# A change to a kernel

A Trainium2 kernel in raw Bass for eight cores. Each change is traced through the code before it is run; then its result is given, and at the end why.

## The inputs

From the reference program:

~~~python
D_MODEL = 1024
BATCH = 4
SEQ = 4096
DEPTH = 1
HEAD_DIM = 64
HEADS_PER_GROUP = D_MODEL // 128
ATT_GROUPS = ((128, 1), (512, 4), (2048, 16))
N_ATT_GROUPS = len(ATT_GROUPS)
N_ATT_HEADS = N_ATT_GROUPS * HEADS_PER_GROUP
ATT_WIDTH = N_ATT_HEADS * HEAD_DIM
ATT_OUT_WIDTH = HEADS_PER_GROUP * HEAD_DIM
ROT_DIM = HEAD_DIM // 4
ROPE_THETA = 500000.0
Q_BLOCK = 128
POOL_WINDOWS = (2, 4, 8, 16)
POOL_GROUPS = len(POOL_WINDOWS)
POOL_GROUP_WIDTH = D_MODEL // 8
POOL_WIDTH = POOL_GROUPS * POOL_GROUP_WIDTH
IN_WIDTH = 3 * ATT_WIDTH + POOL_WIDTH + 2 * D_MODEL
D_FF = -(-8 * D_MODEL // (3 * 256)) * 256
NORM_EPS = 1e-6
kernel_name = "hybrid_dilated_attn_pool_gated_block"
def setup_inputs(seed: int = 0) -> dict:
    key = jax.random.key(seed)
    ks = jax.random.split(key, 16)
    f32 = jnp.float32
    def dense(k, shape, fan_in):
        return jax.random.normal(k, shape, f32) * (fan_in ** -0.5)
    def gain(k, shape):
        return jnp.ones(shape, f32) + 0.02 * jax.random.normal(k, shape, f32)
    return {
        "x": jax.random.normal(ks[0], (BATCH, SEQ, D_MODEL), f32),
        "norm_mix": gain(ks[1], (DEPTH, D_MODEL)),
        "w_in": dense(ks[2], (DEPTH, D_MODEL, IN_WIDTH), D_MODEL),
        "w_pool_group": dense(ks[3], (DEPTH, POOL_GROUPS, POOL_GROUP_WIDTH, POOL_GROUP_WIDTH), POOL_GROUP_WIDTH),
        "pool_scale": gain(ks[4], (DEPTH, POOL_WIDTH)),
        "w_att_branch": dense(ks[5], (DEPTH, ATT_OUT_WIDTH, D_MODEL), ATT_OUT_WIDTH),
        "w_pool_branch": dense(ks[6], (DEPTH, POOL_WIDTH, D_MODEL), POOL_WIDTH),
        "w_out": dense(ks[7], (DEPTH, D_MODEL, D_MODEL), D_MODEL),
        "norm_ffn": gain(ks[8], (DEPTH, D_MODEL)),
        "w_ffn_gate": dense(ks[9], (DEPTH, D_MODEL, D_FF), D_MODEL),
        "w_ffn_up": dense(ks[10], (DEPTH, D_MODEL, D_FF), D_MODEL),
        "w_ffn_down": dense(ks[11], (DEPTH, D_FF, D_MODEL), D_FF),
        "norm_final": gain(ks[12], (D_MODEL,)),
    }
~~~

## The kernel

This version passes the check below. Parts that the changes do not touch are left out, as marked.

~~~python
import numpy as np
import concourse.bass as bass
import concourse.mybir as mybir
from concourse.bass_utils import run_bass_kernel_spmd
from contextlib import ExitStack
from dataclasses import dataclass, field
F32 = mybir.dt.float32
BF16 = mybir.dt.bfloat16
ALU = mybir.AluOpType
AF = mybir.ActivationFunctionType
D = 1024
S = 4096
NT = 2048
DFF = 2816
NJ = 22
EPS = 1e-6
GROUPS = ((128, 1), (512, 4), (2048, 16))
NBLK = (17, 20, 32)
BASE = 16512
UT_H, UT_O, ATT = 0, 8192, 16384
CST, MSK, ONE = 20480, 20608, 21120
A0 = 21248
QK_OFF = (A0, A0 + 3744, A0 + 7968)
V_OFF = (A0 + 2112, A0 + 6048, A0 + 11040)
ACC = A0 + 14112
WP = A0 + 18208
PT = A0 + 21280
RP, RPS, RT1, RT2 = A0 + 22816, A0 + 23584, A0 + 24352, A0 + 24736
TABO = A0 + 25120
NTMP = A0 + 28864
WP2 = A0 + 29888
POOLT = (WP2, A0 + 2048, A0 + 1024, A0)
MERGED, HT4, HT5 = A0 + 3744, A0 + 11936, A0 + 18208
SIG, M12, RING = ACC, ACC + 2048, (TABO, TABO + 2208)
WO = (A0 + 3072, A0 + 24352, A0 + 26656, A0 + 28864, A0 + 29376, A0 + 30912, A0 + 31424, MSK)
ACTT, RS2 = 8192, 19456
FT, SQ2 = ACC, A0
WGU = (TABO, A0 + 3744, A0 + 5792)
WD = (A0 + 7840, A0 + 28192)
SIL = A0 + 10656
OST = (A0 + 27168, A0 + 27680, A0 + 2048, A0 + 2560)
LQK = (4224, 4608, 6144)
TOFF = (0, 2112, 4416)
PIECES = ((2048, 512), (2560, 512), (3072, 512), (3584, 512), (1536, 512), (1024, 512), (512, 512), (0, 512))
LAG, TURN = 15, 5
ADDS = dict(
    one=dict(one=1), vones=dict(vones=1),
    sqa=dict(sq_a=1), sqd=dict(sq_d=1), norm=dict(filled=1, root=2, u=8),
    qk=dict(filled=1, out_a=1), va=dict(filled=1, out_a=1), vd=dict(filled=1, out_d=1),
    gather=dict(rin=32, rps=80), turn=dict(rt=3), back=dict(rout=16, rope=32),
# ... lines 51 to 58 left out
EMPTIED = dict(norm=("root", 1), qk=("out_a", 0), va=("out_a", 0), vd=("out_d", 0), scores=("exp", 0), acc=("acc", 0),
               zhalo=("out_a", 0), z=("out_a", 0), poolmm=("out_a", 0), tanh=("out_a", 0), yp=("out_d", 0),
               light=("gm", 1), yA=("gm", 2), yP=("gm", 1), out=("ht", 0), root2=("root2", 1), down=("ht", 0),
               sil=("sil", 0), actt=("actt", 0))
@dataclass(eq=False)
class Item:
    kind: str
    u: int = 0
    m: int = 0
    c: int = 0
    k: int = 0
    n: int = 512
    part: str = ""
    banks: tuple = ()
    held: tuple = ()
    ref: object = None
    src: object = None
    after: object = None
    at: dict = field(default_factory=dict)
class Plan:
    def __init__(self):
        self.order, self.count = [], dict.fromkeys((s for a in ADDS.values() for s in a), 0)
        self.stood = [None] * 8
        self.nbank, self.nbanks = 0, 4
        self.steps = [(u, s) for u in range(12) for s in range(8)]
        self.ready = [None] * 12
        self.n_item, self.since, self.need, self.even = 0, 0, 1, None
        self.nstep = 0
        self.pend, self.norm_q, self.turns, self.to_gather = [], [], [], []
        self.due = False
        self.marks = {}
        self.ht_at, self.sqf_at, self.sqo_at, self.ft_at, self.fin_at = {}, [None] * 2, [None] * 2, [None] * 2, [None] * 2
        self.tanh_at, self.yp_at, self.branch_at, self.edge_at, self.root_at = {}, {}, {}, {}, [None] * 2
        self.front()
        self.units()
        self.merge_front()
        self.merge()
        self.project()
        self.ffn(0, self.norm_parts(2))
        self.down(0)
        self.ffn(1, self.norm_parts(0))
        self.down_last()
    def put(self, kind, banks=(), **kw):
        it = Item(kind, banks=tuple(banks), **kw)
        it.held = tuple(self.stood[b] for b in it.banks if self.stood[b] is not None)
        for sem, k in ADDS.get(kind, {}).items():
            self.count[sem] += k
        it.at = {**self.count, **self.marks}
        for b in it.banks:
            self.stood[b] = (kind, it)
        self.order.append(it)
        return it
    def emptied_by(self, it, kind, by):
        for b in it.banks:
            if self.stood[b] is not None and self.stood[b][1] is it:
                self.stood[b] = (kind, by)
    def take(self):
        b = 4 + self.nbank % self.nbanks
        self.nbank += 1
        return (b,)
    def tile(self, u, typ, m, part="own", src=None):
        return lambda: self.put("qk", self.take(), u=u, c=typ, m=m, part=part, src=self.source(src))
    def vtile(self, u, blocks, src=None, on_act=False):
        def emit():
            on_dve = u < 2 and not on_act
            it = self.put("vd" if on_dve else "va", self.take(), u=u, ref=blocks, src=self.source(src))
            self.marks["v_d" if on_dve else "v_a", u] = self.count["out_d" if on_dve else "out_a"]
            return it
        return emit
    def source(self, src):
        return self.normed[src] if isinstance(src, int) else src
    def halo(self, u, m=0, src=None):
        return self.tile(u, 1, m, "halo", src)
    def unit_items(self, u):
        items = [self.tile(u, typ, m) for typ in range(2) for m in range(4)]
        items += [self.halo(u, m) for m in range(4 if u % 3 == 2 else 1)]
        blocks = v_blocks(u % 3)
        return items + [self.vtile(u, blocks[b:b + 4]) for b in range(0, len(blocks), 4)], len(items)
    def pair_mode(self, on):
        self.nbanks, self.nbank = 2 if on else 4, 0
    def finish_due(self):
        if self.due and self.norm_q:
            self.put_div()
        self.due = False
    def put_div(self):
        sp, c = self.norm_q.pop(0)
        self.put("div", u=sp, c=c)
    def scores(self, u, s, k=0):
        it = self.put("scores", (0, 1) if k == 0 else (6, 7), u=u, m=s, k=k, c=self.nstep % 3)
        self.nstep += 1
        self.pend.append(it)
    def weighted(self):
        sc = self.pend.pop(0)
        s = sc.m
        self.put("wsum", () if s % 2 else (2, 3), u=sc.u, m=s, ref=sc)
        if s % 2:
            acc = self.put("acc", u=sc.u, m=s // 2)
            self.stood[2] = self.stood[3] = ("acc", acc)
            if sc.u % 3 == 2 and s == 7:
                self.norm_q += [(sc.u // 3, c) for c in range(4)]
    def do_step(self):
        self.finish_due()
        if self.nbanks == 2:
            while self.pend:
                self.weighted()
# ... lines 164 to 166 left out
        else:
            if len(self.pend) > 1:
                self.weighted()
            u, s = self.steps.pop(0)
            self.scores(u, s)
            self.since, self.need = 0, 1 + s % 2 if self.even is None else self.even
        self.due = True
    def turn(self):
        _, u, j = self.turns.pop(0)
        self.put("turn", u=u, m=j)
        if j == 3:
            self.put("back", u=u)
    def finish_turns(self):
        while self.turns:
            self.turn()
    def run(self, item, u_done=None):
        it = item()
        self.n_item += 1
        if u_done is not None:
            self.to_gather.append(u_done)
        if self.to_gather and not self.turns:
            v = self.to_gather.pop(0)
            self.put("gather", u=v)
            self.turns += [(self.n_item + TURN + j, v, j) for j in range(4)]
            self.ready[v] = self.n_item + (LAG if v else 13)
        if self.turns and self.turns[0][0] <= self.n_item:
            self.turn()
        self.since += 1
        if self.since == 2:
            self.finish_due()
        if self.since >= self.need and self.steps:
            r = self.ready[self.steps[0][0]]
            if r is not None and r <= self.n_item:
                if self.steps[0] == (0, 0):
                    self.pair_mode(True)
                self.do_step()
        return it
    def retire(self, u):
        while self.steps and self.steps[0][0] <= u:
            self.do_step()
        while self.pend and self.pend[0].u <= u:
            self.weighted()
    def squares(self, i, c0=0, c1=8, half=-1):
        out = []
        for c in range(c0, c1):
            on_dve = c % 2 if half >= 0 else c in (3, 7)
            out.append(self.put("sqd" if on_dve else "sqa", m=i, c=c, k=half))
        return out
    def norm(self, i, sq, half=-1):
        self.normed[i] = self.put("norm", self.take(), m=i, k=half, ref=sq, after=self.normed[i - 2] if i > 1 else None)
        if i == 5:
            self.marks["u5"] = self.count["u"]
        return self.normed[i]
    def front(self):
        self.normed = [None] * 8
        self.put("one")
        self.put("wp", u=0)
        self.put("vones", u=0)
        self.put("vones", u=1)
        for i in range(3):
            for k in range(2):
                self.put("x", m=i, k=k)
        self.put("wp", u=1)
        b0, b1, b2 = v_blocks(0), v_blocks(1), v_blocks(2)
        sq = {}
        def half_items(h, src):
            return [self.tile(0, typ, h, "half", src) for typ in range(2)] + [self.vtile(0, b0[2 * h:2 * h + 2], src)]
        def of(u, m):
            return [self.tile(u, 0, m, src=m), self.tile(u, 1, m, src=m),
                    self.vtile(u, b0[4 * m:4 * m + 4] if u == 0 else b1[m:16:4], m, u == 0)]
        def norm(i):
            self.norm(i, sq[i])
            if i < 5:
                for k in range(2):
                    self.put("x", m=i + 3, k=k)
            if i < 7:
                sq[i + 1] = self.squares(i + 1)
        self.put("table")
        h0 = self.norm(0, self.squares(0, half=0), 0)
        half1 = self.squares(0, half=1)
        a = half_items(0, h0)
        self.run(a[0])
        h1 = self.norm(0, half1, 1)
        for k in range(2):
            self.put("x", m=3, k=k)
        sq[1] = self.squares(1)
        for item in a[1:] + half_items(1, h1):
            self.run(item)
        norm(1)
        for item in of(1, 0):
            self.run(item)
        norm(2)
        self.put("wp", u=2)
        for item in of(0, 1) + of(1, 1):
            self.run(item)
        norm(3)
        self.put("tab", u=0)
        for item in of(0, 2) + of(1, 2):
            self.run(item)
        norm(4)
        self.put("msk")
        for item in of(0, 3) + of(1, 3):
            self.run(item)
        norm(5)
        self.put("tab", u=1)
        self.run(self.halo(0, 0, 4), 0)
        self.run(self.vtile(0, b0[16:17], 4))
        norm(6)
        norm(7)
        self.put("vones", u=2)
        self.run(self.halo(1, 0, 4), 1)
        self.run(self.vtile(1, b1[16:20], 4))
        self.put("wp", u=3)
        self.put("tab", u=2)
        far = [self.tile(2, typ, m) for typ in range(2) for m in range(4)]
        far += [self.halo(2, m, 7 - m) for m in (3, 2, 1, 0)]
        for k, item in enumerate(far):
            self.run(item, 2 if k == 11 else None)
            if k == 5:
                self.put("wp", u=4)
        for k in range(0, 32, 4):
            self.run(self.vtile(2, b2[k:k + 4]))
        self.put("wp", u=5)
    def units(self):
        for u in range(3, 11):
            self.retire(u - 3)
            items, nqk = self.unit_items(u)
            for k, item in enumerate(items):
                self.run(item, u if k == nqk - 1 else None)
            if u + 3 < 12:
                self.put("wp", u=u + 3)
            if u == 9:
                for gz in range(3):
                    self.put("zw", c=gz)
            if u == 10:
                self.put("zw", c=3)
                self.put("wpg")
    def pooled(self, z):
        while any(p.m == z.m for p in self.b1_pend):
            self.pool_mm()
        k = z.c + 2 + (2 if z.m == 0 else 0)
        self.count["pool"] += k
        p = self.put("pool", c=z.c, m=z.m, n=k, ref=z, after=self.pre_at.get(z.m))
        self.b1_pend.append(p)
        self.pooled_at[z.c, z.m] = p
    def pool_mm(self):
        p = self.b1_pend.pop(0)
        self.pre_at[p.m] = self.put("poolmm", self.take(), c=p.c, m=p.m, ref=p)
        self.marks["poolt"] = self.count["out_a"]
    def z_item(self, gz, tg):
        def emit():
            if len(self.b1_pend) > 2:
                self.pool_mm()
            it = self.put("z", self.take(), c=gz, m=tg, after=self.edge_at.get(gz))
            if tg < 3:
                self.edge_at[gz] = self.put("zedge", c=gz, m=tg, ref=it)
            self.late.append(it)
            return it
        return emit
    def tanh(self, g):
        self.tanh_at[g.m, g.k] = self.put("tanh", m=g.m, k=g.k, ref=g)
        self.emptied_by(g, "tanh", self.tanh_at[g.m, g.k])
    def gate_item(self, n, held=None):
        def emit():
            g = self.put("gate", self.take(), m=n // 2, k=n % 2)
            if held is None:
                self.tanh(g)
            else:
                held.append(g)
            return g
        return emit
    def yp_item(self, it, bank=None):
        def emit():
            self.yp_at[it] = self.put("yp", (bank,) if bank else self.take(), m=it)
        return emit
    def merge_front(self):
        self.retire(8)
        items, nqk = self.unit_items(11)
        for item in items[8:12] + items[16:20]:
            self.run(item)
        self.finish_turns()
        self.pair_mode(False)
        self.put("zhalo", self.take())
        self.late, self.b1_pend, self.pooled_at, self.pre_at = [], [], {}, {}
# ... lines 351 to 353 left out
        self.put("pb", c=0)
        own, vown = items[0:8], items[12:16]
        for item in own[0:4]:
            self.run(item)
        self.retire(9)
        z = [self.z_item(gz, tg) for gz in (3, 2, 1, 0) for tg in range(4)]
# ... lines 360 to 365 left out
        for k, item in enumerate(mix):
# ... lines 367 to 393 left out
        for it in range(4):
            self.yp_item(it)()
        self.put("pb", c=2)
    def gates(self, it):
        s = it % 2
        gs = [self.put("gate", (4 * s + k,), m=it, k=k) for k in range(2)]
        for g in gs:
            self.tanh(g)
    def branches(self, it):
        s = it % 2
        b = self.branch_at[it] = self.put("branches", (4 * s + 2, 4 * s + 3), m=it)
        self.stood[4 * s + 2], self.stood[4 * s + 3] = ("yA", b), ("yP", b)
# ... lines 406 to 409 left out
        for item in g[8:10]:
            item()
        for it in range(32):
# ... lines 413 to 448 left out
    def sumsq(self, c, m, n, k, end=7):
        self.put("sumsq", c=c, m=m, n=n, k=k, ref=self.ht_at[c, m], after=self.sqf_at[c % 2] if c else None)
        if c:
            add = self.sqf_at[c % 2] = self.put("addsq", c=c, m=m, n=n, k=k, part="end" if c == end else "",
                                                after=self.sqo_at[k])
            if c == end:
                self.summed_at = add
# ... lines 456 to 477 left out
    def mean(self, k, bank):
        self.stat_at = self.sqo_at[k] = self.put("mean", (bank,), k=k, src=self.summed_at)
    def root2(self, k):
        m = self.stat[k] if self.stat else self.stat_at
        self.root_at[k] = self.put("root2", k=k, ref=m, after=self.ft_at[k])
        self.emptied_by(m, "root2", self.root_at[k])
    def put_ft(self, m, c):
        self.ft_at[m % 2] = self.put("ft", m=m, c=c, ref=self.root_at[m % 2])
    stat = None
    def norm_parts(self, tg0):
        self.stat = [None, None]
        def squares(tg, c):
            for x_ in (c, c + 1):
                self.sumsq(x_, tg0 + tg, 512, tg)
        def sums(tg):
            self.mean(tg, 4 + tg)
            self.stat[tg] = self.stat_at
        return [x_ for tg in range(2) for x_ in [lambda tg=tg, c=c: squares(tg, c) for c in range(0, 8, 2)]
                + [lambda tg=tg: sums(tg)]]
# ... lines 497 to 524 left out
    def down_last(self):
# ... lines 526 to 534 left out
        def fin():
            dc, t0, n, r = fin_q.pop(0)
            self.fin_at[r.k] = self.put("fin", c=dc, m=t0, n=n, ref=r, k=fk[0])
            fk[0] += 1
        def roots(pi, t0, n):
            m = self.sqo_at[0] = self.put("mean2", (pi % 2,), k=pi, n=n, src=self.summed_at)
            r = self.put("root2", k=pi % 2, n=n, ref=m, src=self.fin_at[pi % 2])
            self.emptied_by(m, "root2", r)
            if pi < 3:
                fin_q.extend((dc, t0, n, r) for dc in range(8))
            return r
        n_, due = 2, None
        for pi, (t0, n) in enumerate(((1024, 512), (1536, 256), (1792, 128), (1920, 128))):
            for dc in range(8):
# ... lines 549 to 556 left out
                if dc == 1 and due:
                    roots(*due)
                for _ in range(min(2 if pi in (0, 3) else 1, len(fin_q))):
                    fin()
            due = (pi, t0, n)
# ... lines 562 to 567 left out
    def __init__(self, eng):
        self.eng, self.met = eng, {}
    def wait_ge(self, sem, value):
        if value > self.met.get(id(sem), 0):
            self.met[id(sem)] = value
            self.eng.wait_ge(sem, value)
def held_value(held):
    kind, it = held
    sem, early = EMPTIED[kind]
    return sem, it.at[sem] - early
class Memory:
    def __init__(self, nc, es):
        self.nc, self.es, self.nview = nc, es, 0
        def dram(name, shape, dt=F32, kind="ExternalInput"):
            return nc.dram_tensor(name, list(shape), dt, kind=kind).ap()
        self.x, self.w_in = dram("x", [128, 8 * 4096]), dram("w_in", [128, 8 * 7168])
        self.tab, self.cst, self.msk = dram("tab", [128, 7488]), dram("cst", [128, 128]), dram("msk", [128, 1024])
        self.wpg, self.wab, self.wpb = dram("wpg", [128, 512]), dram("wab", [128, 4 * D]), dram("wpb", [128, 4 * D])
        self.wout, self.wgu, self.wd = dram("wout", [128, 8 * D]), dram("wgu", [128, 16 * DFF]), dram("wd", [128, 8 * DFF])
        self.oT = dram("oT", [D, NT], kind="ExternalOutput")
        self.rin, self.rout = (dram(n, [2, 32 * 6144], BF16, "Internal") for n in ("rin", "rout"))
        ps_s = es.enter_context(nc.psum_tensor("ps_s", [128, 1024], F32))
        ps_o = es.enter_context(nc.psum_tensor("ps_o", [128, 1024], F32))
        ps_p = es.enter_context(nc.psum_tensor("ps_p", [128, 2048], F32))
        self.ps_score = (ps_s[:, :], ps_p[:, 1024:2048])
        self.ps_o = ps_o[:, :]
        self.bank = [p[:, 512 * i:512 * i + 512] for p, n in ((ps_s, 2), (ps_o, 2), (ps_p, 4)) for i in range(n)]
        f32, bf = self.f32, self.bf
        self.uth, self.uto = (bf(n, o, 16384).rearrange("p (c t) -> p c t", c=8) for n, o in (("uth", UT_H), ("uto", UT_O)))
        self.att = bf("att", ATT, 8192).rearrange("p (c t) -> p c t", c=4)
        self.cstv, self.mskv, self.onev, self.tabv = f32("cst_s", CST, 128), bf("msk_s", MSK, 1024), bf("one_s", ONE, 128), \
            bf("tab_s", TABO, 7488)
        self.wpv = [bf("wp", o, 3072).rearrange("p (c n) -> p c n", c=8) for o in (WP, WP + 1536, WP2)]
        xbuf = [f32("xs", o, 4096) for o in (ATT, ACC, QK_OFF[2])]
        self.piece = [xbuf[i].rearrange("p (c t) -> p c t", c=8) for i in (0, 1, 2, 0, 1, 2, 0, 1)]
        self.half = [xbuf[0][:, 2048 * h:2048 * h + 2048].rearrange("p (c t) -> p c t", c=8) for h in range(2)]
        self.rsv = [f32("rs", NTMP + 512 * j, 512) for j in range(2)]
        self.qk = [bf("qk", QK_OFF[g], LQK[g]) for g in range(3)]
        self.vs = [bf("v", V_OFF[g], NBLK[g] * 192).rearrange("p (b k) -> p b k", k=192) for g in range(3)]
        self.acc2 = f32("acc", ACC, 4096).rearrange("p (e t) -> p e t", e=2)
        self.pts = [bf("pt", PT + 512 * i, 1024) for i in range(3)]
        self.rp, self.rps, self.rt1, self.rt2 = bf("rp", RP, 1536), bf("rps", RPS, 1536), f32("rt", RT1, 384), f32("rt", RT2, 384)
        self.ntm = [f32("ntm", NTMP + 512 * i, 512) for i in range(2)]
        self.zw = [bf("zw", WP + 512 * gz, 1024).rearrange("p (c n) -> p c n", c=8) for gz in range(4)]
        self.wpgv = bf("wpgs", WP + 2048, 512)
        self.zbuf = [[f32("zbuf", (2 * i + k) * 528, 528) for k in range(2)] for i in range(4)]
        self.tab2 = [f32("ta", 4224 + 528 * i, 528) for i in range(2)]
        self.t16 = f32("t16", 5280, 16)
        self.pre = [bf("pre", 5296 + i * 256, 512) for i in range(4)]
        self.poolt = [bf("poolt", o, 2048) for o in POOLT]
# ... lines 618 to 641 left out
    def f32(self, name, off, n):
        return self._at(name, off, n, F32)
    def bf(self, name, off, n):
        return self._at(name, off, n, BF16)
    def _at(self, name, off, n, dt):
        self.nview += 1
        return self.nc.alloc_sbuf_tensor_at(f"{name}_{self.nview}", [128, n], dt, offset=BASE + 4 * off)[:, :]
    def semaphores(self, names):
        for n in names:
            self.sem[n] = self.es.enter_context(self.nc.semaphore(n))
    def u_of(self, i, half=-1):
        t0, n = PIECES[i]
        if half >= 0:
            t0, n = t0 + 256 * half, 256
        return self.uth[:, :, t0:t0 + n] if t0 < 2048 else self.uto[:, :, t0 - 2048:t0 - 2048 + n]
    def x_of(self, i, half=-1):
        return self.piece[i] if half < 0 else self.half[half]
DMA_SEMS = ["cst"] + [f"x{i}" for i in range(8)] + [f"x{i}b" for i in range(8)] + ["msk", "wpg", "rin", "rps", "rout", "rope", "zw", "htin"] + \
    [f"{n}{i}" for n in ("wp", "tab", "wgu", "wd") for i in range(3)] + ["wgua0", "wgua1"] + \
    [f"{n}{i}" for n in ("gg", "ab", "pb") for i in range(2)] + [f"wo{i}" for i in range(8)] + [f"wdl{i}" for i in range(4)] + \
    [f"st{i}" for i in range(10)] + ["sth0", "sth1"]
def x_landed(i, c=0, half=-1):
    if i == 0:
        return "x0b" if half == 1 else "x0"
    return f"x{i}b" if c >= 4 else f"x{i}"
def tile_of(w, o, c, n):
    return w[:, o:o + c * n].rearrange("p (c n) -> p c n", c=c)
def v_blocks(g):
    d = GROUPS[g][1]
    own = [(b, "own", b // (16 // d) + 128 * d * (b % (16 // d))) for b in range(16)]
    return own + [(16 + r, "halo", 2048 - 128 * d + r) for r in range(d)]
def step_blocks(g, s):
    if g == 1:
        r, q0 = s // 2, 2 * (s % 2)
        return [(4 * r + q, 4 * r + q - 1 if q else 16 + r) for q in (q0, q0 + 1)]
    if g == 0:
        return [(b, b - 1 if b else 16) for b in (2 * s, 2 * s + 1)]
    return [(b, 16 + b) for b in (2 * s, 2 * s + 1)]
def mask_of(mskv, g, s):
    o = 0 if g == 2 else (256 if (s == 0 or (g == 1 and s % 2 == 0)) else 512)
    return mskv[:, o:o + 512].unsqueeze(1).broadcast_to([128, 2, 512])
def own_dst(ap, d, m):
    if d == 1:
        return ap[:, 512 * m:512 * m + 512]
    w = 512 // d
    return ap.rearrange("p (r i) -> p r i", r=d)[:, :, w * m:w * m + w]
def by_residue(ap, d):
    return ap if d == 1 else ap.rearrange("p (i r) -> p r i", r=d)
def chunk_view(ap, g, m):
    if g == 0:
        return ap[:, :, 512 * m:512 * m + 512]
    if g == 1:
        return ap[:, :, m:2048:4]
    return ap.rearrange("p e (i r) -> p e r i", r=16)[:, :, 4 * m:4 * m + 4, :]
def chunk_cont(ap, g):
    return ap.rearrange("p (e r i) -> p e r i", e=2, r=4) if g == 2 else ap.rearrange("p (e t) -> p e t", e=2)
def qk_source(it):
    d = GROUPS[it.u % 3][1]
    if it.part == "half":
        return 128 * it.c, "own", 256 * it.m, 256
    if it.part == "own":
        return 128 * it.c, "own", 512 * it.m, 512
    if d == 16:
        return 128, "halo", 512 * it.m, 512
    return 128, "halo", 2048 - 128 * d, 128 * d
def qk_dest(qk, it):
    d = GROUPS[it.u % 3][1]
    if it.part == "half":
        return qk[:, 2048 * it.c + 256 * it.m:2048 * it.c + 256 * it.m + 256]
    if it.part == "own":
        return own_dst(qk[:, 2048 * it.c:2048 * it.c + 2048], d, it.m)
    if d == 16:
        return own_dst(qk[:, 4096:6144], d, it.m)
    return qk[:, 4096:4096 + 128 * d] if d == 1 else qk[:, 4096:4096 + 128 * d].rearrange("p (r i) -> p r i", r=d)
def turn_cols(it):
    g = it.u % 3
    h = LQK[g] // 16
    return h, slice(it.m * h, it.m * h + h), TOFF[g] + it.m * h, TOFF[g] + LQK[g] // 4 + it.m * h
def tensor_program(pe, plan, M):
    S, need = M.sem, Needs(pe)
    tokens = dict(own=M.uto, halo=M.uth)
    def bank_of(it, k=0):
        return M.bank[it.banks[k]]
    def free(it):
        for held in it.held:
            sem, value = held_value(held)
            need.wait_ge(S[sem], value)
    for it in plan.order:
        kind = it.kind
        if kind == "norm":
            u, ps = M.u_of(it.m, it.k), bank_of(it)
            n = u.shape[2]
            need.wait_ge(S["one"], 1)
            free(it)
            for c in range(8):
                sq = it.ref[c]
                sem = "sq_d" if sq.kind == "sqd" else "sq_a"
                need.wait_ge(S[sem], sq.at[sem])
                mm = pe.matmul(ps[:, 0:n], lhsT=M.onev, rhs=u[:, c, :], start=c == 0, stop=c == 7)
            mm.then_inc(S["filled"], 1)
        elif kind == "qk":
            w = M.wpv[it.u % 3]
            wcol, side, col, n = qk_source(it)
            need.wait_ge(S[f"wp{it.u % 3}"], 16 * (it.u // 3 + 1))
            free(it)
            for c in range(8):
                if it.src is not None:
                    need.wait_ge(S["u"], it.src.at["u"] - 7 + c)
                mm = pe.matmul(bank_of(it)[:, 0:n], lhsT=w[:, c, wcol:wcol + 128], rhs=tokens[side][:, c, col:col + n],
                               start=c == 0, stop=c == 7)
            mm.then_inc(S["filled"], 1)
        elif kind in ("va", "vd"):
            w, d = M.wpv[it.u % 3], GROUPS[it.u % 3][1]
            need.wait_ge(S[f"wp{it.u % 3}"], 16 * (it.u // 3 + 1))
            free(it)
            for i, (b, side, t0) in enumerate(it.ref):
                for c in range(8):
                    if it.src is not None:
                        need.wait_ge(S["u"], it.src.at["u"] - 7 + c)
                    mm = pe.matmul(bank_of(it)[:, i * 128:(i + 1) * 128], lhsT=tokens[side][:, c, t0:t0 + 127 * d + 1:d],
                                   rhs=w[:, c, 256:384], start=c == 0, stop=c == 7)
            mm.then_inc(S["filled"], 1)
        elif kind == "scores":
            g = it.u % 3
            qk, ps = M.qk[g], M.ps_score[it.k]
            need.wait_ge(S["rope"], 32 * (it.u + 1))
            free(it)
            for q, (b, pb) in enumerate(step_blocks(g, it.m)):
                for kb, c0 in ((pb, 0), (b, 128)):
                    for e in range(2):
                        pr, o = slice(64 * e, 64 * e + 64), 512 * e + 256 * q + c0
                        mm = pe.matmul(ps[:, o:o + 128], lhsT=qk[pr, 2048 + 128 * kb:2048 + 128 * kb + 128],
                                       rhs=qk[pr, 128 * b:128 * b + 128], start=True, stop=True)
            mm.then_inc(S["scored"], 1)
        elif kind == "wsum":
# ... lines 777 to 781 left out
            need.wait_ge(S["vones"], g + 1)
            free(it)
            for q, (b, pb) in enumerate(step_blocks(g, it.m)):
                for e in range(2):
                    o = 512 * e + 256 * (it.m % 2) + 128 * q
                    p0 = 512 * e + 256 * q
                    pe.matmul(M.ps_o[:, o:o + 128], lhsT=v[:, pb, 64 * e:64 * e + 128], rhs=pt[:, p0:p0 + 128],
                              start=it.m % 2 == 0 and q == 0, stop=False, skip_group_check=True)
                    mm = pe.matmul(M.ps_o[:, o:o + 128], lhsT=v[:, b, 64 * e:64 * e + 128], rhs=pt[:, p0 + 128:p0 + 256],
                                   start=False, stop=it.m % 2 == 1 and q == 1, skip_group_check=True)
            mm.then_inc(S["summed"], 1)
        elif kind == "zhalo":
            need.wait_ge(S["zw"], 64)
            free(it)
            for gz in range(4):
                for c in range(8):
                    mm = pe.matmul(bank_of(it)[:, 16 * gz:16 * gz + 16], lhsT=M.zw[gz][:, c, :], rhs=M.uth[:, c, 2032:2048],
                                   start=c == 0, stop=c == 7)
            mm.then_inc(S["filled"], 1)
        elif kind == "z":
            free(it)
            for c in range(8):
                mm = pe.matmul(bank_of(it), lhsT=M.zw[it.c][:, c, :], rhs=M.uto[:, c, it.m * 512:it.m * 512 + 512],
                               start=c == 0, stop=c == 7)
            mm.then_inc(S["filled"], 1)
        elif kind == "poolmm":
            need.wait_ge(S["pool"], it.ref.at["pool"])
            need.wait_ge(S["wpg"], 16)
            free(it)
            mm = pe.matmul(bank_of(it), lhsT=M.wpgv[:, it.c * 128:it.c * 128 + 128], rhs=M.pre[it.m], start=True, stop=True)
            mm.then_inc(S["filled"], 1)
        elif kind == "gate":
            dc, tg = divmod(it.m, 4)
            need.wait_ge(S[f"gg{dc % 2}"], 32 * (dc // 2 + 1))
            free(it)
            for c in range(8):
                mm = pe.matmul(bank_of(it), lhsT=M.gate_w[dc % 2][it.k][:, c, :], rhs=M.uto[:, c, tg * 512:tg * 512 + 512],
                               start=c == 0, stop=c == 7)
            mm.then_inc(S["filled"], 1)
# ... lines 821 to 862 left out
        elif kind == "mean":
            need.wait_ge(S["sq2d"], it.src.at["sq2d"])
            free(it)
            pe.matmul(bank_of(it), lhsT=M.onev, rhs=M.sqo[it.k], start=True, stop=True).then_inc(S["stat"], 1)
        elif kind == "gu":
            jb, jj = divmod(it.c, 2)
# ... lines 869 to 897 left out
        elif kind == "down":
            t0, n = it.k - 1024, it.n
            need.wait_ge(S[f"wdl{it.c // 2}"], 16)
            need.wait_ge(S["actt"], 44 + 43 + min(it.m, 1))
            free(it)
            for j in range(NJ):
# ... lines 904 to 906 left out
        elif kind == "mean2":
            n = it.n
            need.wait_ge(S["sq2d"], it.src.at["sq2d"])
            free(it)
            pe.matmul(bank_of(it)[:, 0:n], lhsT=M.onev, rhs=M.sqo[0][:, 0:n], start=True, stop=False)
            need.wait_ge(S["sq7"], it.k + 1)
            pe.matmul(bank_of(it)[:, 0:n], lhsT=M.onev, rhs=M.sqo[1][:, 0:n], start=False, stop=True).then_inc(S["stat"], 1)
def ffn_slot(pp, jb):
    n = jb - 2 if pp == 0 else 9 + jb
    return n % 3, n // 3 + 1
def ffn_passed(pp, jb):
    n = (jb - 2 if pp == 0 else 9 + jb) - 3
    return 4 * (n + 3) if n < 9 else 44 + 4 * (n - 8)
def scalar_program(act, plan, M):
    S, need = M.sem, Needs(act)
    eps = M.cstv[:, 96:97]
    den_of = [(64, 128), (0, 64)]
    for it in plan.order:
        kind = it.kind
        if kind == "table":
            need.wait_ge(S["one"], 1)
            act.activation(out=M.rsv[1][:, 0:1], in_=M.onev[:, 0:1], func=AF.Ln)
        elif kind == "sqa":
# ... lines 930 to 1023 left out
        elif kind == "root2":
            n = it.n
            r = M.rs2[it.k][:, 0:n]
            need.wait_ge(S["stat"], it.ref.at["stat"])
            if it.after is not None:
                need.wait_ge(S["ft"], it.after.at["ft"])
            if it.src is not None:
                need.wait_ge(S["fin"], it.src.at["fin"])
            act.activation(out=r, in_=M.bank[it.ref.banks[0]][:, 0:n], func=AF.Ln, scale=1.0, bias=eps).then_inc(S["root2"], 1)
            need.wait_ge(S["root2"], it.at["root2"] - 1)
# ... lines 1034 to 1048 left out
def sumsq_cols(it):
    return slice(it.m, it.m + it.n) if it.m >= 1024 else slice(512 * it.m, 512 * it.m + 512)
def v_views(M, it):
    nb, b0 = len(it.ref), it.ref[0][0]
    by = it.ref[1][0] - b0 if nb > 1 else 1
    out = M.vs[it.u % 3][:, b0:b0 + by * (nb - 1) + 1:by, :].rearrange("p b (h k) -> p b h k", k=64)[:, :, 0:3:2, :]
    return out, M.bank[it.banks[0]][:, 0:nb * 128].rearrange("p (b h k) -> p b h k", b=nb, h=2)
def vector_program(dve, plan, M):
    S, need = M.sem, Needs(dve)
    for it in plan.order:
        kind = it.kind
        if kind == "one":
            dve.memset(M.onev, 1.0 / D).then_inc(S["one"], 1)
        elif kind == "vones":
            if it.u == 2:
                need.wait_ge(S["u"], it.at["u5"])
            dve.memset(M.vs[it.u][:, :, 64:128], 1.0).then_inc(S["vones"], 1)
        elif kind == "sqd":
# ... lines 1067 to 1069 left out
            dve.tensor_tensor(out=M.u_of(it.m, it.k)[:, it.c, :], in0=x, in1=x, op=ALU.mult).then_inc(S["sq_d"], 1)
        elif kind == "norm":
            u, x = M.u_of(it.m, it.k), M.x_of(it.m, it.k)
            o = 256 * max(it.k, 0)
# ... lines 1074 to 1082 left out
        elif kind == "turn":
            h, cols, cs, sn = turn_cols(it)
            rt = it.at["rt"] - 3
            need.wait_ge(S["rps"], 80 * (it.u + 1))
            need.wait_ge(S[f"tab{it.u % 3}"], 16)
            need.wait_ge(S["rt"], rt)
            dve.tensor_tensor(out=M.rt1[:, 0:h], in0=M.rp[:, cols], in1=M.tabv[:, cs:cs + h], op=ALU.mult).then_inc(S["rt"], 1)
            dve.tensor_tensor(out=M.rt2[:, 0:h], in0=M.rps[:, cols], in1=M.tabv[:, sn:sn + h], op=ALU.mult).then_inc(S["rt"], 1)
            need.wait_ge(S["rt"], rt + 2)
            dve.tensor_tensor(out=M.rp[:, cols], in0=M.rt1[:, 0:h], in1=M.rt2[:, 0:h], op=ALU.add).then_inc(S["rt"], 1)
        elif kind == "scores":
            both = M.pts[it.c].rearrange("p (e k) -> p e k", e=2)
            need.wait_ge(S["exp"], it.at["exp"])
            need.wait_ge(S["msk"], 16)
            dve.tensor_tensor(out=both, in0=both, in1=mask_of(M.mskv, it.u % 3, it.m), op=ALU.mult).then_inc(S["masked"], 1)
        elif kind == "acc":
            g = it.u % 3
            po, av = chunk_cont(M.ps_o, g), chunk_view(M.acc2, g, it.m)
            need.wait_ge(S["summed"], it.at["summed"])
            if g == 0:
                if it.u:
                    need.wait_ge(S["att"], 8 * (it.u // 3 - 1) + 2 * (it.m + 1))
                else:
                    need.wait_ge(S["u"], plan.normed[7].at["u"])
                dve.tensor_copy(out=av, in_=po).then_inc(S["acc"], 1)
            else:
                need.wait_ge(S["acc"], it.at["acc"] - 1)
                dve.tensor_tensor(out=av, in0=po, in1=av, op=ALU.add).then_inc(S["acc"], 1)
        elif kind == "div":
            cols = slice(512 * it.c, 512 * it.c + 512)
            need.wait_ge(S["den"], it.at["den"])
            for e in range(2):
                pr = slice(64 * e, 64 * e + 64)
                dve.tensor_tensor(out=M.att[pr, it.u, cols], in0=M.acc2[pr, e, cols], in1=M.ntm[it.c % 2][pr, :],
                                  op=ALU.mult).then_inc(S["att"], 1)
        elif kind == "pool":
            gz, tg, z = it.c, it.m, M.zbuf[it.c][it.m % 2]
            cur, lo, sh, done = z, 0, 1, it.at["pool"] - it.n
            need.wait_ge(S["out_a"], it.ref.at["out_a"])
# ... lines 1122 to 1130 left out
            need.wait_ge(S["pool"], done)
            if it.after is not None:
                need.wait_ge(S["filled"], it.after.at["filled"])
            dve.scalar_tensor_tensor(out=M.pre[tg], in0=cur[:, 16:528], scalar=1.0 / 2 ** (gz + 1), in1=z[:, 16:528],
# ... lines 1135 to 1178 left out
        elif kind == "addsq":
# ... lines 1180 to 1182 left out
            if it.part == "end":
                if it.after is not None:
                    need.wait_ge(S["stat"], it.after.at["stat"])
                out = M.sqo[it.k][:, 0:it.n]
# ... lines 1187 to 1209 left out
                need.wait_ge(S[f"st{k}"], 16 * (it.k // 10))
            dve.scalar_tensor_tensor(out=M.ost[k][:, 0:it.n], in0=M.ht[it.c][:, it.m:it.m + it.n],
                                     scalar=M.cstv[:, 16 + it.c:17 + it.c], in1=M.rs2[it.ref.k][:, 0:it.n], op0=ALU.mult,
                                     op1=ALU.mult).then_inc(S["fin"], 1)
        elif kind == "hgmul":
            need.wait_ge(S["root2"], it.ref.at["root2"])
            need.wait_ge(S["hg"], 4 * it.c + 4)
            dve.tensor_tensor(out=M.hg[it.c], in0=M.hg[it.c], in1=M.rs2[1][:, 0:128].unsqueeze(1).broadcast_to([128, 4, 128]),
                              op=ALU.mult).then_inc(S["hgm"], 1)
def gpsimd_program(pool, plan, M):
    S, need = M.sem, Needs(pool)
    for it in plan.order:
        kind = it.kind
        if kind == "wp":
            u = it.u
            if u == 1:
                need.wait_ge(S["x0b"], 16)
            elif u == 2:
                need.wait_ge(S["x3b"], 16)
            elif u == 3:
                need.wait_ge(S["filled"], it.at["filled"])
                need.wait_ge(S["rps"], 80)
            elif u > 3:
                need.wait_ge(S["filled"], it.at["filled"])
                need.wait_ge(S["summed"], it.at["summed"])
            pool.dma_start(out=M.wpv[u % 3], in_=tile_of(M.w_in, 3072 * u, 8, 384)).then_inc(S[f"wp{u % 3}"], 16)
        elif kind == "tab":
            g = it.u
            if g < 2:
                need.wait_ge(S["x3b" if g == 0 else "x4b"], 16)
            cols = slice(TOFF[g], TOFF[g] + LQK[g] // 2)
            pool.dma_start(out=M.tabv[:, cols], in_=M.tab[:, cols]).then_inc(S[f"tab{g}"], 16)
        elif kind == "msk":
            need.wait_ge(S["x4b"], 16)
            pool.dma_start(out=M.mskv, in_=M.msk).then_inc(S["msk"], 16)
        elif kind == "back":
            g = it.u % 3
            n = LQK[g]
            s = M.rout[it.u % 2, 0:32 * n]
            rows = s.rearrange("(q x) -> q x", x=n)
            need.wait_ge(S["rt"], it.at["rt"])
            pool.dma_start(out=s.rearrange("(p x) -> p x", x=n // 4), in_=M.rp[:, 0:n // 4]).then_inc(S["rout"], 16)
            need.wait_ge(S["rout"], 16 * (it.u + 1))
            for e in range(2):
                pool.dma_start(out=M.qk[g][64 * e:64 * e + 16, :], in_=rows[16 * e:16 * e + 16, :]).then_inc(S["rope"], 16)
        elif kind == "zw":
            need.wait_ge(S["filled"], it.at["filled"])
            pool.dma_start(out=M.zw[it.c], in_=tile_of(M.w_in, 36864 + 1024 * it.c, 8, 128)).then_inc(S["zw"], 16)
        elif kind == "wpg":
# ... lines 1259 to 1289 left out
        elif kind == "wgu":
# ... lines 1291 to 1294 left out
            pool.dma_start(out=M.wguv[i], in_=tile_of(M.wgu, 4096 * it.c, 8, 512)).then_inc(S[f"wgu{i}"], 16)
        elif kind == "wd" and not it.part:
            if it.c >= 2:
                need.wait_ge(S["downd"], 4 * (it.c - 1))
            pool.dma_start(out=M.wdv[it.c % 2], in_=tile_of(M.wd, 5632 * it.c, NJ, 256)).then_inc(S[f"wd{it.c % 2}"], 16)
        elif kind == "wd":
            need.wait_ge(S["downd"], 12 if it.c == 0 else 16)
            if it.c >= 2:
                need.wait_ge(S["fu"], 88)
            pool.dma_start(out=M.wdv[it.c], in_=tile_of(M.wd, 5632 * it.c, NJ, 256)).then_inc(S[f"wdl{it.c}"], 16)
def sync_program(sp, plan, M):
    S, need = M.sem, Needs(sp)
    sp.dma_start(out=M.cstv, in_=M.cst).then_inc(S["cst"], 16)
    for it in plan.order:
        kind = it.kind
        if kind == "x" and it.m == 0:
            sp.dma_start(out=M.half[it.k], in_=tile_of(M.x, 2048 * it.k, 8, 256)).then_inc(S["x0b" if it.k else "x0"], 16)
        elif kind == "x":
            if it.m > 2:
                need.wait_ge(S["u"], plan.normed[it.m - 3].at["u"])
            sp.dma_start(out=M.piece[it.m][:, 4 * it.k:4 * it.k + 4, :],
                         in_=tile_of(M.x, 4096 * it.m + 2048 * it.k, 4, 512)).then_inc(S[x_landed(it.m, 4 * it.k)], 16)
        elif kind == "gather":
            u, g = it.u, it.u % 3
            n = LQK[g]
            s = M.rin[u % 2, 0:32 * n]
            rows, fine = s.rearrange("(q x) -> q x", x=n), s.rearrange("(p x) -> p x", x=n // 4)
            need.wait_ge(S["out_a"], it.at["out_a"])
            for e in range(2):
                sp.dma_start(out=rows[16 * e:16 * e + 16, :], in_=M.qk[g][64 * e:64 * e + 16, :]).then_inc(S["rin"], 16)
            need.wait_ge(S["rin"], 32 * (u + 1))
            need.wait_ge(S["rout"], 16 * u)
            sp.dma_start(out=M.rp[:, 0:n // 4], in_=fine).then_inc(S["rps"], 16)
            for e in range(2):
                for h in range(2):
# ... lines 1330 to 1355 left out
def build_program():
    nc = bass.Bass("TRN2", target_bir_lowering=False)
    plan = Plan()
    with ExitStack() as es:
        M = Memory(nc, es)
        M.semaphores(dict.fromkeys([*plan.count, *DMA_SEMS]))
        with nc.Block() as block:
            @block.tensor
            def _(pe):
                tensor_program(pe, plan, M)
            @block.scalar
            def _(act):
                scalar_program(act, plan, M)
            @block.vector
            def _(dve):
                vector_program(dve, plan, M)
            @block.gpsimd
            def _(pool):
                gpsimd_program(pool, plan, M)
            @block.sync
            def _(sp):
                sync_program(sp, plan, M)
    return nc
_NC_CACHE = {}
def _host_consts(hf):
# ... lines 1381 to 1384 left out
    cs, sn = np.cos(ang).astype(f32), np.sin(ang).astype(f32)
    tab = np.zeros((128, 7488), f32)
    for g, (_, d) in enumerate(GROUPS):
        h = 128 * d
        own = 2048 + np.arange(2048).reshape(2048 // d, d).T.reshape(-1)
        halo = 2048 - h + np.arange(h).reshape(128, d).T.reshape(-1)
        cols = np.concatenate([own, own, halo])
        n = len(cols) // 4
        for p in range(128):
# ... lines 1394 to 1414 left out
    def tiled(w, cols, n):
        k = w.shape[0] // 128
        t = w[:, cols].reshape(k, 128, len(cols) // n, n).transpose(1, 2, 0, 3)
        return np.ascontiguousarray(t.reshape(128, -1))
# ... lines 1419 to 1439 left out
        tab, msk = _host_consts(hf)
# ... lines 1441 to 1468 left out
~~~

## The check

Each version is built for the chip and then run in the instruction-level simulator with its race detector on. The run must end, and the outputs must be finite and agree with the reference within bounds. A version can fail by a data race, a semaphore race, a deadlock, NaN or inf, wrong values, a read of memory that it has not written, or a refusal by the build. The simulator fills memory that was never written with NaN and refuses most reads of bytes that still belong to an earlier tile.

## Change 1, to the kernel above

~~~diff
--- before.py
+++ after.py
@@ -74,12 +74,13 @@
     ref: object = None
     src: object = None
     after: object = None
+    side: list = None
     at: dict = field(default_factory=dict)
 class Plan:
     def __init__(self):
         self.order, self.count = [], dict.fromkeys((s for a in ADDS.values() for s in a), 0)
         self.stood = [None] * 8
-        self.nbank, self.nbanks = 0, 4
+        self.nbank, self.nbanks = 0, 8
         self.steps = [(u, s) for u in range(12) for s in range(8)]
         self.ready = [None] * 12
         self.n_item, self.since, self.need, self.even = 0, 0, 1, None
@@ -113,7 +114,7 @@
             if self.stood[b] is not None and self.stood[b][1] is it:
                 self.stood[b] = (kind, by)
     def take(self):
-        b = 4 + self.nbank % self.nbanks
+        b = 8 - self.nbanks + self.nbank % self.nbanks if self.nbanks > 2 else 4 + self.nbank % 2
         self.nbank += 1
         return (b,)
     def tile(self, u, typ, m, part="own", src=None):
@@ -125,6 +126,12 @@
             self.marks["v_d" if on_dve else "v_a", u] = self.count["out_d" if on_dve else "out_a"]
             return it
         return emit
+    def side_by_side(self, items):
+        for item in items:
+            self.run(item)
+        items = self.order[-len(items):]
+        for it in items:
+            it.side = items
     def source(self, src):
         return self.normed[src] if isinstance(src, int) else src
     def halo(self, u, m=0, src=None):
@@ -245,46 +252,59 @@
         h0 = self.norm(0, self.squares(0, half=0), 0)
         half1 = self.squares(0, half=1)
         a = half_items(0, h0)
-        self.run(a[0])
+        self.side_by_side(a[0:2])
+        self.run(a[2])
         h1 = self.norm(0, half1, 1)
         for k in range(2):
             self.put("x", m=3, k=k)
         sq[1] = self.squares(1)
-        for item in a[1:] + half_items(1, h1):
-            self.run(item)
+        a = half_items(1, h1)
+        self.side_by_side(a[0:2])
+        self.run(a[2])
+        a = of(1, 0)
+        self.run(a[0])
+        self.run(a[1])
         norm(1)
-        for item in of(1, 0):
-            self.run(item)
+        self.put("wp", u=2)
+        self.run(a[2])
+        a, b = of(0, 1), of(1, 1)
+        self.side_by_side(a[0:2] + b[0:2])
         norm(2)
-        self.put("wp", u=2)
-        for item in of(0, 1) + of(1, 1):
-            self.run(item)
+        self.run(a[2])
+        self.run(b[2])
+        a, b = of(0, 2), of(1, 2)
+        self.side_by_side(a[0:2] + b[0:2])
         norm(3)
         self.put("tab", u=0)
-        for item in of(0, 2) + of(1, 2):
+        self.run(a[2])
+        self.run(b[2])
+        for item in of(0, 3):
             self.run(item)
         norm(4)
         self.put("msk")
-        for item in of(0, 3) + of(1, 3):
+        self.run(self.halo(0, 0, 4), 0)
+        self.run(self.vtile(0, b0[16:17], 4))
+        for item in of(1, 3):
             self.run(item)
         norm(5)
+        self.put("wp", u=3)
         self.put("tab", u=1)
-        self.run(self.halo(0, 0, 4), 0)
-        self.run(self.vtile(0, b0[16:17], 4))
-        norm(6)
-        norm(7)
         self.put("vones", u=2)
         self.run(self.halo(1, 0, 4), 1)
         self.run(self.vtile(1, b1[16:20], 4))
-        self.put("wp", u=3)
-        self.put("tab", u=2)
+        self.pair_mode(False)
         far = [self.tile(2, typ, m) for typ in range(2) for m in range(4)]
-        far += [self.halo(2, m, 7 - m) for m in (3, 2, 1, 0)]
+        far += [self.halo(2, m, 7 - m) for m in (3, 2)]
+        far += [self.vtile(2, b2[k:k + 4]) for k in range(0, 16, 4)]
+        far += [self.halo(2, m, 7 - m) for m in (1, 0)]
         for k, item in enumerate(far):
-            self.run(item, 2 if k == 11 else None)
+            if k in (4, 11):
+                norm(6 if k == 4 else 7)
+            self.run(item, 2 if k == 15 else None)
             if k == 5:
+                self.put("tab", u=2)
                 self.put("wp", u=4)
-        for k in range(0, 32, 4):
+        for k in range(16, 32, 4):
             self.run(self.vtile(2, b2[k:k + 4]))
         self.put("wp", u=5)
     def units(self):
@@ -599,7 +619,7 @@
             bf("tab_s", TABO, 7488)
         self.wpv = [bf("wp", o, 3072).rearrange("p (c n) -> p c n", c=8) for o in (WP, WP + 1536, WP2)]
         xbuf = [f32("xs", o, 4096) for o in (ATT, ACC, QK_OFF[2])]
-        self.piece = [xbuf[i].rearrange("p (c t) -> p c t", c=8) for i in (0, 1, 2, 0, 1, 2, 0, 1)]
+        self.piece = [xbuf[i].rearrange("p (c t) -> p c t", c=8) for i in (0, 1, 2, 0, 1, 2, 1, 0)]
         self.half = [xbuf[0][:, 2048 * h:2048 * h + 2048].rearrange("p (c t) -> p c t", c=8) for h in range(2)]
         self.rsv = [f32("rs", NTMP + 512 * j, 512) for j in range(2)]
         self.qk = [bf("qk", QK_OFF[g], LQK[g]) for g in range(3)]
@@ -739,6 +759,20 @@
                 need.wait_ge(S[sem], sq.at[sem])
                 mm = pe.matmul(ps[:, 0:n], lhsT=M.onev, rhs=u[:, c, :], start=c == 0, stop=c == 7)
             mm.then_inc(S["filled"], 1)
+        elif it.side is not None:
+            if it is not it.side[0]:
+                continue
+            for one in it.side:
+                need.wait_ge(S[f"wp{one.u % 3}"], 16 * (one.u // 3 + 1))
+                free(one)
+            for c in range(8):
+                need.wait_ge(S["u"], it.src.at["u"] - 7 + c)
+                for one in it.side:
+                    wcol, side, col, n = qk_source(one)
+                    mm = pe.matmul(bank_of(one)[:, 0:n], lhsT=M.wpv[one.u % 3][:, c, wcol:wcol + 128],
+                                   rhs=tokens[side][:, c, col:col + n], start=c == 0, stop=c == 7)
+                    if c == 7:
+                        mm.then_inc(S["filled"], 1)
         elif kind == "qk":
             w = M.wpv[it.u % 3]
             wcol, side, col, n = qk_source(it)
@@ -1103,7 +1137,7 @@
                 if it.u:
                     need.wait_ge(S["att"], 8 * (it.u // 3 - 1) + 2 * (it.m + 1))
                 else:
-                    need.wait_ge(S["u"], plan.normed[7].at["u"])
+                    need.wait_ge(S["u"], plan.normed[6].at["u"])
                 dve.tensor_copy(out=av, in_=po).then_inc(S["acc"], 1)
             else:
                 need.wait_ge(S["acc"], it.at["acc"] - 1)
@@ -1222,10 +1256,8 @@
         kind = it.kind
         if kind == "wp":
             u = it.u
-            if u == 1:
-                need.wait_ge(S["x0b"], 16)
-            elif u == 2:
-                need.wait_ge(S["x3b"], 16)
+            if u == 2:
+                need.wait_ge(S["x2b"], 16)
             elif u == 3:
                 need.wait_ge(S["filled"], it.at["filled"])
                 need.wait_ge(S["rps"], 80)
@@ -1236,11 +1268,11 @@
         elif kind == "tab":
             g = it.u
             if g < 2:
-                need.wait_ge(S["x3b" if g == 0 else "x4b"], 16)
+                need.wait_ge(S["x4b" if g == 0 else "x6b"], 16)
             cols = slice(TOFF[g], TOFF[g] + LQK[g] // 2)
             pool.dma_start(out=M.tabv[:, cols], in_=M.tab[:, cols]).then_inc(S[f"tab{g}"], 16)
         elif kind == "msk":
-            need.wait_ge(S["x4b"], 16)
+            need.wait_ge(S["x5b"], 16)
             pool.dma_start(out=M.mskv, in_=M.msk).then_inc(S["msk"], 16)
         elif kind == "back":
             g = it.u % 3
@@ -1308,10 +1340,12 @@
     for it in plan.order:
         kind = it.kind
         if kind == "x" and it.m == 0:
+            if it.k == 1:
+                need.wait_ge(S["x0"], 16)
             sp.dma_start(out=M.half[it.k], in_=tile_of(M.x, 2048 * it.k, 8, 256)).then_inc(S["x0b" if it.k else "x0"], 16)
         elif kind == "x":
             if it.m > 2:
-                need.wait_ge(S["u"], plan.normed[it.m - 3].at["u"])
+                need.wait_ge(S["u"], plan.normed[min(it.m - 3 + it.m // 6, 4)].at["u"])
             sp.dma_start(out=M.piece[it.m][:, 4 * it.k:4 * it.k + 4, :],
                          in_=tile_of(M.x, 4096 * it.m + 2048 * it.k, 4, 512)).then_inc(S[x_landed(it.m, 4 * it.k)], 16)
         elif kind == "gather":
~~~

### Trace

**1. The diff, hunk by hunk.**
- `Item.side`: new field. `nbanks` starts at 8, and `take` returns banks 0..7 when 8, 4..7 when 4, 4..5 when 2.
- `side_by_side`: runs items and ties the last entries of `order` into one group.
- `front`: reorders projections, norms, `wp`, `tab`, `msk`. Unit 2's tiles now start before norms 6 and 7. `pair_mode(False)` comes before `far`.
- `piece`: x6 moves to xbuf1 (ACC) and x7 to xbuf0 (ATT).
- Tensor program: a new `it.side` branch interleaves the groups over c.
- Vector: the first `acc` waits for `normed[6]`, not `normed[7]`.
- Pool: other waits for `wp`, `tab`, `msk`.
- Sync: x0's second half waits for x0; x6 and x7 wait for `normed[4]`.

**2. Does `self.order[-len(items):]` hold exactly the group?** The groups run at `n_item` 1–2, 4–5, 10–13 and 16–19. The first `u_done` is item 25, so no gather, turn or step is inserted earlier. Each `run` puts one `qk`, and the slice is exact.

**3. The group on TensorE.** All members share one source norm, so `it.src.at["u"] - 7 + c` serves each. `filled` is incremented at c==7 in member order, which equals plan order, so every `at["filled"]` matches. The other members meet `continue`. Four accumulations are open at once. The Trainium skill's PSUM page says `first_mm` clears the whole 2 KiB bank in the written quadrants, but each member has its own bank, so none is cleared by another.

**4. Banks by hand.**
- h0 0; a 1, 2, 3; h1 4; a 5, 6, 7; `of(1,0)` tiles 0, 1; norm1 2; v 3.
- Group 4–7; norm2 0; v 1, 2. Group 3–6; norm3 7; v 0, 1.
- `of(0,3)` 2, 3, 4; norm4 5; halo0 6; its v 7.
- `of(1,3)` 0, 1, 2; norm5 3; halo1 4; its v 5.
- `far[0..3]` 4, 5, 6, 7; norm6 4; `far[4..6]` 5, 6, 7.

The first scores take 0, 1 and the first wsum 2, 3. Both call `free`, and `stood` names the last tenants: two `qk` (`out_a`), a `vd` (`out_d`) and norm5 (`root` minus 1). The new use of banks 0–3 is released by `held_value`.

**5. Can a group wait for itself?** The group on 4–7 needs `root` of h1, `out_a` of two earlier tiles and `out_d` of an earlier v. All come from items before it in `order`. Its `u` value is norm1's, put before it. No cycle appears.

**6. x loads.** x3 (xbuf0) waits for normed[0], which is h1 after overwriting. x4 waits for normed[1] and x5 for normed[2]. For x6, `min(6-3+1, 4)` is 4, and xbuf1 last held x4. For x7, `min(5, 4)` is 4, and xbuf0 last held x3, which is earlier. Each reuse has its wait.

**7. ACC and ATT.** The first `acc` overwrites x6's buffer; its new wait on `normed[6]` is the right one for the swapped pieces. ATT holds x7 and is written by `div` after unit 2. `far[15]` is the halo from norm 7, so TensorE waits for its `u` before unit 2's gather, and `den` follows that chain. The swap is consistent.

**8. Do `far` halos read finished tokens?** Own tiles read `uto`; TensorE already waited for norm 3 in `of(0,3)`. Halos m=3, 2 use norms 4, 5 at k=8, 9. Norm 7 is put before k=11; m=1, 0 come at k=14, 15 with norms 6, 7. `gather` for unit 2 follows k=15, when all twelve q/k tiles are out.

**9. Pool.** `wp` 3 overwrites `wpv[0]`. Its last reader, `vtile(0, b0[16:17])`, precedes it and is inside `it.at["filled"]`. `rps` 80 comes from gather 0 (item 25), queued on sync after x7, so Pool gets past it. `tab` 1 waits for x6b, which precedes gather 0. `back` 0 comes at item 33, before `wp` 4 at k=5. `wpv[1]`'s last reader, `vtile(1, b1[16:20])`, also precedes `wp` 4. The dropped x0b wait protected no bytes: `WP+1536` starts past ACC's end at A0+18208.

**10. x5 against unit 2.** x5 lies at A0+7968..12064, which is `qk[2]` and the start of `vs[2]`. VectorE reads it in norm 5. `vones` 2 waits for `it.at["u5"]`. What holds ScalarE's drains of `far` back?
- `far[1]` takes bank 5, whose tenant is the `vd` put after norm 5, so TensorE waits for `out_d`, and VectorE has by then issued and finished norm 5 in its FIFO. Later tiles follow in TensorE's order.
- `far[0]` takes bank 4, whose tenant is halo1 (`out_a`). Halo1 waited only for norm 4's `u`. Norm 5's own `after` is `normed[3]`, and norm 7, whose `after` is `normed[5]`, now comes later.

So `far[0]` has no printed wait on norm 5. It writes columns 0–31 of each residue, over x5's chunks 0 and 1.

**11. Can step 10 be closed?** The ScalarE code for `qk` is left out. The plan records a mark, `self.marks["u5"]`, in every later item's `at`, and a printed writer over x5 (`vones`) waits for it although it is on the reading engine itself. A ScalarE drain of unit 2 waiting for the same mark would fit, but it cannot be confirmed. This place stays open.

**12. `vs[2]`.** `far[10..13]` are `va` tiles over x5's tail, after `far[1]` on TensorE, so they are ordered by the `out_d` wait of step 10.

**13. Weighing.** Banks, semaphore counts, buffer swaps and DMA waits all close. The riskiest new access is ScalarE's drain of `far[0]` into x5's bytes. The lines that bear on it are the `u5` mark and its use as a wait; if ScalarE's hidden code lacks that wait, a data race is met first. With the rest of the rework consistent, and a printed writer over x5 (`vones`) guarded explicitly, a pass is forecast narrowly.

Verdict before the run: it passes the check (chance of passing: 57 in 100).

### Result

The version passed the check. It also gave the right result on a Trainium2 chip.

## Why change 1 passed

A near version deadlocked:

~~~text
DeadlockException: Deadlock detected!
simulate(): machine quiescent with 5 timeline(s) still parked — deadlock:
  Core 0: DVE waits for an instruction of its own.
  Core 0: DVE is stuck at I-11585 (EventSemaphore, just before kernel.py:1141): u (Sem106) is 64 and must be >= 72. DVE I-11597 (TensorScalarPtr, kernel.py:1111) would add 1, but comes 12 instructions after this wait, on the same engine; 7 more instructions would add to it.
[cut]
~~~

From that version to this one:

~~~diff
--- before.py
+++ after.py
@@ -620,5 +620,5 @@
         self.wpv = [bf("wp", o, 3072).rearrange("p (c n) -> p c n", c=8) for o in (WP, WP + 1536, WP2)]
         xbuf = [f32("xs", o, 4096) for o in (ATT, ACC, QK_OFF[2])]
-        self.piece = [xbuf[i].rearrange("p (c t) -> p c t", c=8) for i in (0, 1, 2, 0, 1, 2, 0, 1)]
+        self.piece = [xbuf[i].rearrange("p (c t) -> p c t", c=8) for i in (0, 1, 2, 0, 1, 2, 1, 0)]
         self.half = [xbuf[0][:, 2048 * h:2048 * h + 2048].rearrange("p (c t) -> p c t", c=8) for h in range(2)]
         self.rsv = [f32("rs", NTMP + 512 * j, 512) for j in range(2)]
@@ -1138,5 +1138,5 @@
                     need.wait_ge(S["att"], 8 * (it.u // 3 - 1) + 2 * (it.m + 1))
                 else:
-                    need.wait_ge(S["u"], plan.normed[7].at["u"])
+                    need.wait_ge(S["u"], plan.normed[6].at["u"])
                 dve.tensor_copy(out=av, in_=po).then_inc(S["acc"], 1)
             else:
@@ -1346,5 +1346,5 @@
         elif kind == "x":
             if it.m > 2:
-                need.wait_ge(S["u"], plan.normed[it.m - 3].at["u"])
+                need.wait_ge(S["u"], plan.normed[min(it.m - 3 + it.m // 6, 4)].at["u"])
             sp.dma_start(out=M.piece[it.m][:, 4 * it.k:4 * it.k + 4, :],
                          in_=tile_of(M.x, 4096 * it.m + 2048 * it.k, 4, 512)).then_inc(S[x_landed(it.m, 4 * it.k)], 16)
~~~

The easiest place to break is the first `acc` on VectorE. `front` now puts `norm(7)` at `k == 11` of `far`, while unit 0's steps may start at item 38 (`ready[0]` is 25 + 13), which is `far[6]`. The copy into `acc2` can therefore stand ahead of norm 7 on the same in-order engine.

Two halves and norms 1 to 6 give `u` 16 + 48 = 64; norm 7 raises it to 72. The near version kept `plan.normed[7].at["u"]`, and its message says just that: `u` is 64, must be >= 72, and the adding instruction comes 12 later on DVE, with 7 more after it. Those are norm 7's eight increments.

Here the wait is `plan.normed[6].at["u"]`, 64, and norm 6 is put at `k == 4`, before any step. That shorter wait is sound only because the `piece` order puts x6 in ACC and x7 in ATT. ACC then waits for x6's reader alone; ATT is next written, after x7's load, by `div`, after unit 2, whose last halo needs norm 7. Since x6 now follows x4 in ACC, its load waits for `normed[4]`. The kernel before the change could wait for `normed[7]` because norms 6 and 7 stood before `far`.

The trace in hindsight. The forecast was right. Steps 6 and 7 treat the lines that differ from the near version: they justify the buffer swap and the wait on `normed[6]` as memory protection. No step asked whether norm 7 comes after the first `acc` on VectorE, the fault shown by the near run; step 5 tested only TensorE groups for cycles.

Step 12 is false for one tile of four: "`far[10..13]` are `va` tiles over x5's tail". x5 covers the first 1024 words of `vs[2]`; blocks are 96 words, so blocks 0 to 10 overlap. `far[13]` writes blocks 12 to 15, from word 1152, and misses it.

Steps 10 and 11 left `far[0]` against x5 open on left-out ScalarE lines. The clean race-detector run settles that some ordering exists; that it is a `u5` wait remains likely, not shown.

To carry over. When a change moves a producer later on an in-order engine, list that engine's earlier waits on its semaphore and compare each value with what has been produced by then; if such a wait is shortened, check which buffer it guarded and the reload wait of any buffer swapped with it.
